# A change to a kernel

A Trainium2 kernel in raw Bass. Each change is traced through the code before it is run; then its result is given, and at the end why.

## The inputs

From the reference program:

~~~python
D_MODEL = 1024
BATCH = 1
SEQ = 1024
DEPTH = 1
CHUNK = 64
N_BRANCH = 3
BRANCH_WIDTH = D_MODEL // 2
POOL_WINDOWS = (2, 4, 8, 16)
N_POOL_GROUPS = len(POOL_WINDOWS)
POOL_GROUP = BRANCH_WIDTH // N_POOL_GROUPS
CONV_K = 3
SB_HEAD_DIM = 64
SB_HEADS = BRANCH_WIDTH // SB_HEAD_DIM
Q_BLOCK = 128
RMS_EPS = 1e-6
IN_SIZES = (BRANCH_WIDTH,) * 10 + (N_BRANCH * D_MODEL,)
N_IN = sum(IN_SIZES)
GRID_W = 64
CTX_LEN = 256
MLA_HEADS = 8
MLA_Q_RANK = 256
MLA_KV_RANK = 256
MLA_NOPE = 64
MLA_ROPE = 32
MLA_V = 64
MLA_SCALE = (MLA_NOPE + MLA_ROPE) ** -0.5
RET_HEADS = 4
RET_DK = 128
RET_DV = 128
RET_CHUNK = 128
D_FF = 2816
CONV_WIDTH = 3
ROPE_BASE = 10000.0
EPS = 1e-6
MLA_WIDTH = MLA_HEADS * MLA_V
RET_WIDTH = RET_HEADS * RET_DV
MIX_WIDTH = MLA_WIDTH + RET_WIDTH
IN_SIZES_2 = (MLA_Q_RANK, MLA_KV_RANK, MLA_ROPE, RET_HEADS * RET_DK, RET_HEADS * RET_DK, RET_WIDTH, RET_WIDTH)
IN_SPLITS = tuple(int(v) for v in np.cumsum(IN_SIZES_2)[:-1])
def setup_inputs(seed=0):
    out = dict(first_inputs(seed))
    for name, value in second_inputs(seed + 1).items():
        if name != "x":
            out[name + "_2"] = value
    return out
def setup_inputs(seed=0):
    import zlib
    import numpy as np
    out = dict(_drawn_inputs(seed))
    spreads = {}
    factors = {'conv_b': 8.0,
     'ctx_2': 3.283,
     'c_ctx_2': 2.7,
     'b_ada_2': 3.52,
     'g_norm1_2': 8.0,
     'g_q_2': 8.0,
     'w_uq_2': 5.086,
     'g_kv_2': 8.0,
     'g_ret_2': 8.0,
     'g_norm2_2': 8.0,
     'conv_b_2': 8.0,
     'g_final_2': 2.827}
    for name, (base, spread) in spreads.items():
        noise = np.random.default_rng([zlib.crc32(name.encode()), seed]).standard_normal(out[name].shape)
        drawn = base * np.exp(spread * noise) if base else spread * noise
        out[name] = __import__('jax').numpy.asarray(drawn.astype(out[name].dtype))
    for name, factor in factors.items():
        out[name] = (out[name] * factor).astype(out[name].dtype)
    return out
~~~

## The kernel

This version passes the check below. Parts that the changes do not touch are left out, as marked.

~~~python
from contextlib import ExitStack, contextmanager
import numpy as np
import concourse.bass as bass
from concourse import mybir
F32 = mybir.dt.float32
F32R = mybir.dt.float32r
ACT = mybir.ActivationFunctionType
ALU = mybir.AluOpType
AX = mybir.AxisListType
P = 128
S = 1024
CTX = 256
SC = S + CTX
# ... lines 14 to 16 left out
BT = W // P
NCH = S // 512
UNIT = 1024
EPS = 1e-6
POOL_WINDOWS = (2, 4, 8, 16)
HD = 64
PAIRS = BT
MLA_SCALE = 96.0 ** -0.5
RET_SCALE = 128.0 ** -0.5
RH = 4
NC = S // P
NCC = CTX // P
# ... lines 29 to 66 left out
def rope_tables():
# ... lines 68 to 75 left out
    half = []
# ... lines 77 to 81 left out
    mla = np.zeros((P, S))
# ... lines 83 to 85 left out
class At:
    def __init__(self, base, per=0, i=None):
        self.base, self.per, self.i = base, per, i
# ... lines 89 to 96 left out
    def half(self, extra=0):
        return self.base // 2 + extra if self.i is None else (self.per // 2) * self.i + (self.base // 2 + extra)
class Chain:
    def __init__(self, eng, sem):
        self.eng, self.sem, self.n, self.i, self.per, self.start = eng, sem, 0, None, 0, 0
    def value(self):
        return self.n if self.i is None else self.per * self.i + self.n
    def __call__(self, ins):
        self.n += 1
        ins.then_inc(self.sem, 1)
        self.eng.wait_ge(self.sem, self.value())
    @contextmanager
    def body(self, i, per, times):
        self.i, self.per, self.start = i, per, self.n
        yield
        assert self.n - self.start == per, f"{self.n - self.start} steps in a body of {per}"
        self.i, self.n = None, self.start + per * times
class Core:
    pass
STAGES = (
    ("sb", PAIRS, 4, 4),
    ("merge_sb", 2, 6, 8),
    ("pool", 2, 6, 6),
    ("merge_pool", 2, 6, 8),
    ("conv", BT, 4, 4),
    ("merge_conv", 2, 6, 8),
# ... lines 123 to 129 stand in the diff
    ("down", 1, 2, 8),
)
FIRST_UNIT, FIRST_TILE, _u, _t = {}, {}, 0, 2
for _name, _steps, _units, _tiles in STAGES:
    FIRST_UNIT[_name], FIRST_TILE[_name] = _u, _t
    _u, _t = _u + _steps * _units, _t + _steps * _tiles
NUNITS = _u
ADA = 4
ADA_STEP, _u = {}, 0
for _name, _steps, _, _ in STAGES:
    if _name in ("merge_sb", "pool", "merge_pool", "conv", "merge_conv"):
        ADA_STEP[_name] = _u
        _u += _steps
assert ADA * _u == 6 * DT
BLOCKS = [(qc, kb, a, max(0, kb - 4 * qc) * P)
# ... lines 145 to 150 stand in the diff
        with nc.sbuf_tensor(name, shape, dt) as t:
            return t
    with nc.sbuf_tensor(f"{name}_before", [P, int(kb * 256)], F32):
        with nc.sbuf_tensor(name, shape, dt) as t:
            pass
    return t
def lay_out(nc, ctx):
# ... lines 158 to 160 left out
    k.raw = place(nc, "weights_raw", 16, [P, 2, UNIT], F32)
# ... lines 162 to 170 left out
    k.idle = place(nc, "idle", 33.75, [P, 4], F32)
    B = 34
# ... lines 173 to 178 left out
    T = B + 96
# ... lines 180 to 209 left out
    k.py = place(nc, "pool_y", T2 + 24, [P, S], F32)
# ... lines 211 to 221 left out
    k.kpe = place(nc, "key_rotated", 148, [P, SC], F32)
# ... lines 223 to 231 left out
    k.kz = [[place(nc, f"ret_k_tokens_{d}_{p}", 148 + 10 * n + 5 * m, [P, NC + NCC, P], F32R)
             for m, p in enumerate(("hi", "lo"))] for n, d in enumerate(("fwd", "bwd"))]
    k.st = [[place(nc, f"ret_states_{d}_{p}", 148 + 10 * n + 5 * m, [P, NC, P], F32R)
             for m, p in enumerate(("hi", "lo"))] for n, d in enumerate(("fwd", "bwd"))]
    k.rvt = [place(nc, f"ret_v_tokens_{p}", 168 + 5 * m, [P, NC + NCC, P], F32R) for m, p in enumerate(("hi", "lo"))]
    k.rkf = [place(nc, f"ret_k_features_{p}", 178 + 4 * m, [P, S], F32R) for m, p in enumerate(("hi", "lo"))]
    k.rqf = [place(nc, f"ret_q_then_scores_{p}", 186 + 4 * m, [P, S], F32R) for m, p in enumerate(("hi", "lo"))]
    k.rxf = [place(nc, f"ret_q_decayed_{p}", 194 + 4 * m, [P, S], F32R) for m, p in enumerate(("hi", "lo"))]
    k.dec = place(nc, "ret_decays", 202, [P, 5, P], F32)
    k.zeta = place(nc, "ret_zeta", 204.5, [P, 4], F32)
    k.lg = place(nc, "log_gamma", 204.6875, [P, 4 * RH], F32)
    k.cqn = [place(nc, f"latent_q_{p}", 34 + 8 * m, [P, 2, S], F32R) for m, p in enumerate(("hi", "lo"))]
# ... lines 244 to 261 stand in the diff
    k.fg = place(nc, "ff_g", 170, [P, 2, S], F32)
    k.fs = place(nc, "ff_silu", 178, [P, S], F32)
    k.ps = ctx.enter_context(nc.psum_tensor("psum", [P, 8 * 512], F32))
    k.sems = {}
    def sem(name):
        if name not in k.sems:
            k.sems[name] = ctx.enter_context(nc.semaphore(name))
        return k.sems[name]
    k.sem = sem
    k.T, k.B = T, B
    k.x_ready = lambda eng, c: eng.wait_ge(sem(f"x_loaded{c // 512}"), 16)
    return k
def tile_bank(slot):
    return 1536 * slot
def one(t, i):
    return t[:, bass.ds(i, 1), :].rearrange("p a n -> p (a n)")
def f32(ap):
    return ap.bitcast(F32)
def three(pe, out, lhs, rhs, start, stop, loose=False, first=None):
    (lh, ll), (rh, rl) = lhs, rhs
    mm = pe.matmul(out, lh, rh, start=start, stop=False, skip_group_check=loose)
    if first is not None:
        mm.then_inc(first, 1)
    pe.matmul(out, lh, rl, start=False, stop=False, skip_group_check=loose)
    return pe.matmul(out, ll, rh, start=False, stop=stop, skip_group_check=loose)
def gemm_tile(k, pe, tile, unit, lhs, rhs, depth, width=S, new_unit=True, ready=None, by_chunk=False):
    if new_unit:
        pe.wait_ge(k.sem("weights_split"), unit.value(1))
    pe.wait_ge(k.sem(f"tile_read{tile.slot}"), tile.half(0))
    c0 = tile_bank(tile.slot)
    first = k.sem("unit_started") if new_unit else None
    chunks = [(c, min(512, width - c)) for c in range(0, width, 512)]
    if by_chunk:
        for n, (c, w) in enumerate(chunks):
            for i in range(depth):
                ready(i, n)
                mm = three(pe, k.ps[:, c0 + c:c0 + c + w], lhs(i), rhs(i, c, w), i == 0, i == depth - 1, first=first)
                first = None
        mm.then_inc(k.sem("tile_done"), 1)
        return
    for i in range(depth):
        if ready is not None:
            ready(i, 0)
        for c, w in chunks:
            (lh, ll), (rh, rl) = lhs(i), rhs(i, c, w)
            mm = pe.matmul(k.ps[:, c0 + c:c0 + c + w], lh, rh, start=i == 0, stop=False)
            if first is not None:
                mm.then_inc(first, 1)
                first = None
            pe.matmul(k.ps[:, c0 + c:c0 + c + w], lh, rl, start=False, stop=False)
        for c, w in chunks:
            (lh, ll), (rh, rl) = lhs(i), rhs(i, c, w)
            mm = pe.matmul(k.ps[:, c0 + c:c0 + c + w], ll, rh, start=False, stop=i == depth - 1)
    mm.then_inc(k.sem("tile_done"), 1)
def unit_block(k, slot, stride=P, base=0):
    return lambda i: (k.wh[:, slot, base + i * stride:base + i * stride + P],
                      k.wl[:, slot, base + i * stride:base + i * stride + P])
def act_of(h, l):
    return lambda i, c, w: (h[:, i, c:c + w], l[:, i, c:c + w])
def full_gemm(k, pe, tile, unit, **how):
    gemm_tile(k, pe, tile, unit, unit_block(k, unit.slot), act_of(k.hh, k.hl), DT, **how)
def ada_load(k, act, a, stage, i, j):
# ... lines 324 to 326 left out
    src = a.w_ada[n] if isinstance(n, int) else a.w_ada[bass.ds(n, 1)].rearrange("a p n -> (a p) n")
    act.dma_start(k.adaw[:, :], src).then_inc(k.sem("ada_loaded"), 16)
def ada_product(k, pe, stage, i, j):
# ... lines 330 to 333 left out
    for t in range(DT):
        mm = pe.matmul(k.ps[:, 3072 + 2 * j:3074 + 2 * j], k.adaw[:, P * t:P * t + P], k.scf[:, 2 * t:2 * t + 2],
                       start=t == 0, stop=t == DT - 1)
    mm.then_inc(k.sem("ada_used"), 1)
def ada_store(k, dve, stage, i):
    s = ADA_STEP[stage]
    dve.wait_ge(k.sem("ada_used"), ADA * i + (ADA * s + ADA + 1))
    dve.tensor_copy(k.mod[:, bass.ds(ADA * i + ADA * s, ADA), :],
                    k.ps[:, 3072:3072 + 2 * ADA].rearrange("p (t n) -> p t n", n=2)).then_inc(k.sem("ada_read"), 1)
def bank(k, tile, width=S, c=0):
    b = tile_bank(tile.slot) + c
    return k.ps[:, b:b + width]
def wait_tile(k, eng, tile):
    eng.wait_ge(k.sem("tile_done"), tile.value(-1))
def read_tile(k, ins, tile):
    return ins.then_inc(k.sem(f"tile_read{tile.slot}"), 1)
def at_stage(stage, what, i, j):
# ... lines 351 to 362 stand in the diff
    if last // 2 > first // 2:
        with sp.Fori(first // 2, last // 2) as r:
            for s in range(2):
                load(s, 2 * r + s, 2 * r + (s - 1))
    if last % 2 and last > first:
        load(0, last - 1, last - 2)
def split_unit(k, pool, s, loaded, ready, started):
    pool.wait_ge(k.sem(f"raw_loaded{s}"), loaded)
    if started is not None:
        pool.wait_ge(k.sem("unit_started"), started)
    pool.tensor_tensor(k.wh[:, s, :], k.raw[:, s, :], k.one32[:, 0:1].to_broadcast([P, UNIT]), ALU.mult
                       ).then_inc(k.sem("weights_hi"), 1)
    pool.wait_ge(k.sem("weights_hi"), ready)
    pool.tensor_tensor(k.wl[:, s, :], k.raw[:, s, :], f32(k.wh[:, s, :]), ALU.subtract
                       ).then_inc(k.sem("weights_split"), 1)
def split_weights(k, pool, first, last):
    if first % 2:
        split_unit(k, pool, 1, 16 * (first // 2) + 16, first + 1, first)
        first += 1
    with pool.Fori(first // 2, last // 2) as r:
        for s in range(2):
            split_unit(k, pool, s, 16 * r + 16, 2 * r + (s + 1), 2 * r + s)
    if last % 2:
        split_unit(k, pool, 0, 16 * (last // 2) + 16, last, last - 1)
# ... lines 387 to 396 left out
def square_scalar(k, act, n, src, c0, w, first, behind=0):
# ... lines 398 to 406 left out
    act.activation(dst, src, ACT.Square).then_inc(k.sem("square_done"), 1)
    n.q += 1
def square_add(k, eng, n, c0, w, first):
# ... lines 410 to 412 left out
    eng.wait_ge(k.sem("square_done"), n.q)
# ... lines 414 to 424 left out
def stat_root_scalar(k, act, n, chunks, features):
    for c0, w in chunks:
# ... lines 427 to 429 left out
        act.activation(k.root[:, :w], k.ps[:, 3072 + 512 * (n.c % 2):3072 + 512 * (n.c % 2) + w], ACT.Sqrt,
                       bias=EPS, scale=1.0 / features).then_inc(k.sem("stat_root"), 1)
# ... lines 432 to 457 left out
def apply_vector(k, dve, ap, src, gain, c0, w=512):
# ... lines 459 to 463 left out
def apply_scalar(k, act, ap, hi, bias=None, w=512):
# ... lines 465 to 469 left out
        act.activation(t, t, ACT.Identity, bias=bias).then_inc(k.sem("normed_biased"), 1)
        act.wait_ge(k.sem("normed_biased"), ap.biased)
    act.activation(hi, t, ACT.Copy).then_inc(k.sem("normed_hi"), 1)
def apply_low(k, pool, ap, hi, lo, w=512):
# ... lines 474 to 478 left out
def sb_tensor(k, pe):
    with pe.Fori(0, PAIRS) as i:
# ... lines 481 to 484 left out
        for t in range(NC):
            mm = pe.transpose(k.ps[:, 3072 + P * t:3072 + P * t + P], k.vy[:, P * t:P * t + P],
                              k.const[:, CONSTS["ident"]:CONSTS["ident"] + P])
        mm.then_inc(k.sem("sb_v_turned"), 1)
        for slot in range(2):
            last = at_stage("sb", "tile", i, 2 + slot)
            pe.wait_ge(k.sem(f"tile_read{last.slot}"), last.half(1))
        pe.wait_ge(k.sem("sb_v_split"), i + 1)
        for step in range(NB + LAG_OUT):
# ... lines 494 to 505 left out
            if 0 <= n < NB:
                qc, kb, a, off = BLOCKS[n]
                b = 3072 + 512 * a
                head = kb == 4 * qc + 3
# ... lines 510 to 537 left out
        def tile(j):
            t = at_stage("sb", "tile", i, j)
            wait_tile(k, act, t)
            return bank(k, t)
# ... lines 542 to 548 left out
        for step in range(NB + 6):
# ... lines 550 to 580 left out
    for step in range(2, NB + 6):
# ... lines 582 to 597 left out
        for j, (hi, lo, scale) in enumerate(((k.qh, k.ql, HD ** -0.5), (k.kh, k.kl, 1.0))):
# ... lines 599 to 605 left out
        for step in range(NB + LAG_OUT):
# ... lines 607 to 774 left out
        src, bufs, d = k.pv, [k.pa, k.pb], 1
# ... lines 776 to 886 left out
    for j, (first, v, g) in enumerate(((DT, 0, "g1"), (DT, 1, "g1"), (4 * DT, 0, "g2"))):
# ... lines 888 to 969 left out
    for j, width in enumerate(LATENTS):
        if j == 2:
            pe.wait_ge(k.sem("ctx_split"), 1)
        h2_gemm(k, pe, at_stage("latents", "tile", 0, j), at_stage("latents", "unit", 0, j), width,
                ready=None if j else ready, by_chunk=j == 0)
# ... lines 975 to 982 left out
        t = at_stage("latents", "tile", 0, j)
# ... lines 984 to 1020 left out
    t = at_stage("latents", "tile", 0, 4)
# ... lines 1022 to 1029 left out
RK, RV, RQ, RKT, RVT, RSC, RG, RDF, RDB, RO, RM, RVAR = range(12)
def ret_tensor(k, pe):
    ident = k.const[:, CONSTS["ident"]:CONSTS["ident"] + P]
# ... lines 1033 to 1037 left out
    with pe.Fori(0, RH) as i:
# ... lines 1039 to 1043 left out
        for j, width in ((RK, SC), (RV, SC), (RQ, S)):
            h2_gemm(k, pe, tile(j), at_stage("ret", "unit", i, j), width)
        for j, src, ready in ((RKT, k.rk, "ret_k_roped"), (RVT, k.rv, None)):
# ... lines 1047 to 1054 left out
            mm.then_inc(k.sem("tile_done"), 1)
# ... lines 1056 to 1059 left out
        mm.then_inc(k.sem("tile_done"), 1)
# ... lines 1061 to 1069 left out
            mm.then_inc(k.sem("tile_done"), 1)
# ... lines 1071 to 1081 left out
        mm.then_inc(k.sem("tile_done"), 1)
        for n, (j, pair) in enumerate(((RM, k.rxf), (RVAR, k.rkf))):
            b = begin(j)
            pe.wait_ge(k.sem("ret_stat_split"), 2 * i + (n + 1))
            for c in range(NCH):
                s = slice(512 * c, 512 * c + 512)
                pe.matmul(k.ps[:, b + 512 * c:b + 512 * c + 512], k.ones[:, :], pair[0][:, s], start=True, stop=False)
                mm = pe.matmul(k.ps[:, b + 512 * c:b + 512 * c + 512], k.ones[:, :], pair[1][:, s], start=False, stop=True)
            mm.then_inc(k.sem("tile_done"), 1)
def ret_scalar(k, act, a, ch):
# ... lines 1092 to 1096 left out
    with act.Fori(0, RH) as i, ch.body(i, 1, RH):
        tile = lambda j: at_stage("ret", "tile", i, j)
        lf, lb = k.lg[:, bass.ds(i, 1)], k.lg[:, bass.ds(i + RH, 1)]
        for src, dst, s in ((C("fwd"), k.dec[:, 0, :], lf), (C("bwd"), k.dec[:, 1, :], lb),
                            (C("xf"), k.dec[:, 3, :], lf), (C("xb"), k.dec[:, 4, :], lb),
                            (C("zf", 1), k.zeta[:, 0:1], lf), (C("zb", 1), k.zeta[:, 1:2], lb)):
# ... lines 1103 to 1114 left out
        for d in range(2):
            act.activation(k.kz[d][0][:, :, :], bank(k, tile(RKT), SC).rearrange("p (c n) -> p c n", n=P), ACT.Copy,
                           scale=k.zeta[:, 2 + d:3 + d]).then_inc(k.sem("ret_kz_hi"), 1)
# ... lines 1118 to 1137 left out
        read_tile(k, act.activation(k.rs[:, :, :], bank(k, tile(RVAR)).rearrange("p (c n) -> p c n", n=P), ACT.Sqrt,
                                    bias=EPS, scale=1.0 / P), tile(RVAR))
        act.wait_ge(k.sem("ret_out"), i + 1)
        act.dma_start(a.o_store[:, bass.ds(i + BT, 1), :].rearrange("p a n -> p (a n)"), k.rq[:, :]
                      ).then_inc(k.sem("ret_stored"), 16)
        act.wait_ge(k.sem("ret_stored"), 16 * i + 16)
        ch(act.activation(k.idle[:, 1:2], k.idle[:, 1:2], ACT.Copy))
def ret_vector(k, dve, ch):
# ... lines 1146 to 1149 left out
        ps = bank(k, t)
# ... lines 1151 to 1160 left out
    with dve.Fori(0, RH) as i, ch.body(i, PER, RH):
# ... lines 1162 to 1174 left out
        for d in range(2):
            dve.wait_ge(k.sem("ret_kz_hi"), 2 * i + 2)
            ins = dve.scalar_tensor_tensor(k.kz[d][1][:, :, :], kt, k.zeta[:, 2 + d:3 + d], f32(k.kz[d][0][:, :, :]),
# ... lines 1178 to 1191 left out
        dve.wait_ge(k.sem(f"tile_read{t.slot}"), t.half(1))
        for d, (j, x) in enumerate(((RDF, k.rxf), (RDB, k.rkf))):
# ... lines 1194 to 1198 left out
            dve.tensor_tensor(x[1][:, :], buf, f32(x[0][:, :]), ALU.subtract).then_inc(k.sem("ret_decayed_split"), 1)
# ... lines 1200 to 1202 left out
            order = list(range(NC)) if d == 0 else list(range(NC - 1, -1, -1))
# ... lines 1204 to 1207 left out
            for p, c in zip(order, order[1:]):
                ins = dve.scalar_tensor_tensor(k.rs[:, c, :], k.rs[:, p, :], g, inc(p), ALU.mult, ALU.add)
# ... lines 1210 to 1213 left out
            dve.wait_ge(k.sem(f"tile_read{t.slot}"), t.half(1))
# ... lines 1215 to 1219 left out
        dve.tensor_tensor(k.rxf[1][:, :], k.rq[:, :], f32(k.rxf[0][:, :]), ALU.subtract).then_inc(k.sem("ret_stat_split"), 1)
# ... lines 1221 to 1223 left out
        dve.wait_ge(k.sem(f"tile_read{t.slot}"), t.half(1))
        ch(dve.tensor_tensor(k.rv[:, 0:S], k.rt[:, :], k.rt[:, :], ALU.mult))
        dve.wait_ge(k.sem("ret_stat_hi"), 2 * i + 2)
        dve.tensor_tensor(k.rkf[1][:, :], k.rv[:, 0:S], f32(k.rkf[0][:, :]), ALU.subtract).then_inc(k.sem("ret_stat_split"), 1)
        t = tile(RVAR)
        dve.wait_ge(k.sem(f"tile_read{t.slot}"), t.half(1))
# ... lines 1230 to 1234 left out
        dve.wait_ge(k.sem("ret_stored"), 16 * i + 16)
def latents_back_sync(k, sp, a):
    t = at_stage("ret", "tile", RH - 1, RG)
    wait_tile(k, sp, t)
    sp.wait_ge(k.sem("latents_stored"), 48)
    for dst, src, name in ((k.cqr[:, :, :], a.cq_store, "cq"), (k.ckvr[:, :, :], a.ckv_store, "ckv"),
                           (k.kpr[64:96, :], a.kpe_store, "kpe")):
        sp.dma_start(dst, src).then_inc(k.sem(f"{name}_back"), 16)
# ... lines 1243 to 1249 stand in the diff
            pool.wait_ge(k.sem("latents_split"), n)
        one = k.one32[:, 0:1] if rows == P else k.one32[64:96, 0:1]
        pool.tensor_tensor(hi, src, one.to_broadcast([rows, w]), ALU.mult).then_inc(k.sem("latents_hi"), 1)
        pool.wait_ge(k.sem("latents_hi"), n + 1)
# ... lines 1254 to 1421 stand in the diff
        act.wait_ge(k.sem(f"o_back{i // 2 * 2}"), 16)
        act.activation(k.hh[:, i, :], k.outr[:, i, :], ACT.Copy).then_inc(k.sem("o_hi"), 1)
    for j in range(DT):
# ... lines 1425 to 1428 left out
    for c in range(NCH):
        for i in range(DT):
            apply_scalar(k, act, ap, k.hh[:, i, 512 * c:512 * c + 512], bias=k.mod[:, 3 * DT + i, 0:1])
def out2_vector(k, dve, n, ap):
    for m, i in enumerate(O_ORDER):
        dve.wait_ge(k.sem("o_hi"), m + 1)
        dve.tensor_tensor(k.hl[:, i, :], k.outr[:, i, :], f32(k.hh[:, i, :]), ALU.subtract).then_inc(k.sem("o_split"), 1)
    dve.wait_ge(k.sem("x1_back"), 16)
    for j in range(DT):
        t = at_stage("out2", "tile", 0, j)
        wait_tile(k, dve, t)
        dve.scalar_tensor_tensor(k.x[:, j, :], bank(k, t), k.mod[:, 2 * DT + j, 0:1], k.x[:, j, :],
                                 ALU.mult, ALU.add).then_inc(k.sem("x2_done"), 1)
# ... lines 1442 to 1458 left out
def up_tensor(k, pe, stage, i, ready=None):
# ... lines 1460 to 1467 left out
def up_scalar(k, act, stage, i, step):
    if stage == "ffn":
        act.wait_ge(k.sem("ff_split"), 2 * step)
# ... lines 1471 to 1516 left out
    up_tensor(k, pe, "up0", 0, ready)
# ... lines 1518 to 1525 left out
    split_scalar(k, act, 0, at_stage("up0", "tile", 0, 3))
# ... lines 1527 to 1542 left out
def end_vector(k, dve, n):
    for j in range(DT):
        t = at_stage("down", "tile", 0, j)
        wait_tile(k, dve, t)
        dve.scalar_tensor_tensor(k.x[:, j, :], bank(k, t), k.mod[:, 5 * DT + j, 0:1], k.x[:, j, :],
                                 ALU.mult, ALU.add).then_inc(k.sem("x3_done"), 1)
# ... lines 1549 to 1560 left out
def end_sync(k, sp, a):
    for c in range(NCH):
        s = slice(512 * c, 512 * c + 512)
        for h in range(2):
            sp.wait_ge(k.sem("finished"), DT * c + 4 * h + 4)
            sp.dma_start(a.out[:, 4 * h:4 * h + 4, s], k.outr[:, 4 * h:4 * h + 4, s]).then_inc(k.sem("out_stored"), 16)
    sp.wait_ge(k.sem("out_stored"), 16 * 2 * NCH)
class Arrays:
    pass
def two_blocks_program(nc, stream, w_ada, x, context, params, consts, ret_table, mla_table, out):
    a = Arrays()
    a.w_ada, a.x, a.ctx, a.ret_table, a.mla_table, a.out, a.params, a.consts = w_ada, x, context, ret_table, mla_table, out, params, consts
# ... lines 1573 to 1576 left out
    a.o_store = nc.dram_tensor("o_store", (P, DT, S), F32).ap()
    with ExitStack() as ctx:
        k = lay_out(nc, ctx)
# ... lines 1580 to 1589 stand in the diff
            n, ap = Norms(), Applies()
            pool.wait_ge(k.sem("one32"), 1)
            split_unit(k, pool, 0, 16, 1, None)
            low_parts(k, pool, ap, k.hh, k.hl)
            n.pass_over(2 * DT, 2)
            sb_gpsimd(k, pool)
# ... lines 1596 to 1604 stand in the diff
        def _(act):
            ch = Chain(act, k.sem("scalar_steps"))
            n, ap = Norms(), Applies()
# ... lines 1608 to 1624 left out
        def _(dve):
# ... lines 1626 to 1644 left out
        def _(pe):
# ... lines 1646 to 1671 left out
def weight_stream(i):
# ... lines 1673 to 1691 left out
    kpe = w2[:, 512:544]
# ... lines 1693 to 1732 left out
def kernel(**inputs):
# ... lines 1734 to 1736 left out
    ret_table, mla_table = rope_tables()
# ... lines 1738 to 1748 left out
~~~

## The check

Each version is built for the chip and then run in the instruction-level simulator with its race detector on. The run must end, and the outputs must be finite and agree with the reference within bounds. A version can fail by a data race, a semaphore race, a deadlock, NaN or inf, wrong values, a read of memory that it has not written, or a refusal by the build. The simulator fills memory that was never written with NaN and refuses most reads of bytes that still belong to an earlier tile. The race detector takes semaphore waits and drains, with what follows from them, as order. Queue order serves between TensorE's matmuls and transposes, except in the row-tile case below; on another engine it does not order a compute instruction's write after an earlier compute instruction's read, whatever the distance. It also counts as data races, when nothing orders them, two engines on one PSUM bank and 32-partition quadrant, reads included; two matmuls from different row tiles of one tiling mode into one bank and quadrant; and two Pool instructions in which different Q7 cores both read or both write the same 16 partitions, the cores being counted from each operand's start partition. A wait on an engine's compute instruction covers its earlier compute instructions. Most reads of SBUF or PSUM bytes last written under another tensor's name are refused, padding included.

## Change 1, to the kernel above

~~~diff
--- before.py
+++ after.py
@@ -123,7 +123,9 @@
     ("out1", 1, DT, DT),
     ("latents", 1, 5, 5),
     ("ret", RH, 4, 12),
-    ("mla", PAIRS, 2, 36),
+    ("mla_first", 1, 1, 3),
+    ("mla", PAIRS - 1, 2, 38),
+    ("mla_last", 1, 1, 35),
     ("out2", 1, DT, DT),
     ("up0", 1, 4, 4),
     ("ffn", FT // 2 - 1, 6, 12),
@@ -145,6 +147,7 @@
           for qc in range(NCH) for kb in range(4 * qc + 3, -1, -1) for a in range(2)]
 NB = len(BLOCKS)
 NLOGIT, NEX = 7, 3
+NPROBS = 3
 NORMED = 3
 def place(nc, name, kb, shape, dt):
     if kb == 0:
@@ -244,18 +247,20 @@
     k.ckvn = [place(nc, f"latent_kv_{p}", 50 + 10 * m, [P, 2, SC], F32R) for m, p in enumerate(("hi", "lo"))]
     k.cqr = place(nc, "latent_q_back", 70, [P, 2, S], F32)
     k.ckvr = place(nc, "latent_kv_back", 78, [P, 2, SC], F32)
-    k.mk = [place(nc, f"mla_k_{p}", 88 + 5 * m, [P, SC], F32R) for m, p in enumerate(("hi", "lo"))]
-    k.mq = [place(nc, f"mla_q_{p}", 98 + 4 * m, [P, S], F32R) for m, p in enumerate(("hi", "lo"))]
-    k.mv = [place(nc, f"mla_v_{p}", 106 + 5 * m, [P, NC + NCC, P], F32R) for m, p in enumerate(("hi", "lo"))]
-    k.mvr = place(nc, "mla_v_raw", 116, [P, SC], F32)
-    k.mqf = place(nc, "mla_q_f32", 121, [P, S], F32)
-    k.mqt = place(nc, "mla_q_part", 125, [P, S], F32)
-    k.mtab = place(nc, "mla_table", 129, [P, S], F32)
+    k.mk = [[place(nc, f"mla_k{s}_{p}", (88, 103)[s] + 5 * m, [P, SC], F32R) for m, p in enumerate(("hi", "lo"))]
+            for s in range(2)]
     k.kpr = place(nc, "key_rotated_back", 98, [P, SC], F32)
+    k.mq = [[place(nc, f"mla_q{s}_{p}", (70, 124)[s] + 4 * m, [P, S], F32R) for m, p in enumerate(("hi", "lo"))]
+            for s in range(2)]
+    k.mvr = place(nc, "mla_v_raw", 78, [P, SC], F32)
+    k.mqf = place(nc, "mla_q_f32", 83, [P, S], F32)
+    k.mqt = place(nc, "mla_q_part", 98, [P, S], F32)
+    k.mv = [place(nc, f"mla_v_{p}", 114 + 5 * m, [P, NC + NCC, P], F32R) for m, p in enumerate(("hi", "lo"))]
+    k.mtab = place(nc, "mla_table", 132, [P, S], F32)
     k.pt = [place(nc, f"probs_turned_{p}", 138 + 20 * m, [P, 2, NC + NCC, 2 * P], F32R) for m, p in enumerate(("hi", "lo"))]
-    k.probs = place(nc, "probs", 183, [P, 2, SC], F32)
-    k.mo = place(nc, "mla_out", 193, [P, S], F32)
-    k.stat = place(nc, "softmax_stats", 197, [P, 4, 16], F32)
+    k.probs = place(nc, "scores_then_probs", 183, [P, NPROBS, SC], F32)
+    k.mo = place(nc, "mla_out", 198, [P, S], F32)
+    k.stat = place(nc, "softmax_stats", 202, [P, 4, 16], F32)
     k.fh = place(nc, "ff_hi", B + 64, [P, 2, S], F32R)
     k.fl = place(nc, "ff_lo", B + 72, [P, 2, S], F32R)
     k.fa = place(nc, "ff_a", 162, [P, 2, S], F32)
@@ -351,12 +356,14 @@
     first = (FIRST_UNIT if what == "unit" else FIRST_TILE)[stage]
     per = next(s[2 if what == "unit" else 3] for s in STAGES if s[0] == stage)
     return At(first + per * i + j) if isinstance(i, int) else At(first + j, per, i)
+def load_unit(k, sp, s, src, split):
+    if split is not None:
+        sp.wait_ge(k.sem("weights_split"), split)
+    sp.dma_start(k.raw[:, s, :], src).then_inc(k.sem(f"raw_loaded{s}"), 16)
 def load_weights(k, sp, stream, first, last):
     def load(s, u, split):
-        if split is not None:
-            sp.wait_ge(k.sem("weights_split"), split)
         src = stream[u] if isinstance(u, int) else stream[bass.ds(u, 1)].rearrange("a p n -> (a p) n")
-        sp.dma_start(k.raw[:, s, :], src).then_inc(k.sem(f"raw_loaded{s}"), 16)
+        load_unit(k, sp, s, src, split)
     while first < last and (first < 2 or first % 2):
         load(first % 2, first, first - 1 if first >= 2 else None)
         first += 1
@@ -1243,7 +1250,7 @@
 def latents_back_gpsimd(k, pool):
     pieces = [(k.cqr[:, j, :], [m[:, j, :] for m in k.cqn], "cq", S, P) for j in range(2)]
     pieces += [(k.ckvr[:, j, :], [m[:, j, :] for m in k.ckvn], "ckv", SC, P) for j in range(2)]
-    pieces += [(k.kpr[64:96, :], [m[64:96, :] for m in k.mk], "kpe", SC, 32)]
+    pieces += [(k.kpr[64:96, :], [m[64:96, :] for m in mk], "kpe", SC, 32) for mk in k.mk]
     for n, (src, (hi, lo), name, w, rows) in enumerate(pieces):
         pool.wait_ge(k.sem(f"{name}_back"), 16)
         if rows != P:
@@ -1254,168 +1261,226 @@
         pool.tensor_tensor(lo, src, f32(hi), ALU.subtract).then_inc(k.sem("latents_split"), 1)
     pool.wait_ge(k.sem("latents_split"), len(pieces))
 QB = S // P
-HEAD_ORDER = [("S", 0)]
-for _q in range(1, QB + 1):
-    HEAD_ORDER += ([("S", _q)] if _q < QB else []) + [("T", _q - 1)]
-    if _q % 2 == 1 and _q > 1:
-        HEAD_ORDER += [("O", _q // 2 - 1)]
-HEAD_ORDER += [("O", QB // 2 - 1)]
-_tile = {}
-for _what in HEAD_ORDER:
-    if _what[0] != "O":
-        _tile[_what] = 2 + len(_tile)
-HEAD_TILES = 2 + len(_tile)
+def pair_order(more):
+    order = []
+    for g in range(2 * QB + 2):
+        if g < 2 * QB:
+            order.append(("S", g))
+        if g >= 2:
+            order.append(("T", g - 2))
+        if g >= 4 and g % 2 == 0:
+            order.append(("O", (g - 4) // 2))
+        what = {3: "Q", 4: "K", 6: "V"}.get(g % QB) if g < 2 * QB else None
+        if what and (g < QB or more):
+            order.append((what, 1 if g < QB else 0))
+    return order + [("O", QB - 1)]
+def pair_tiles(order):
+    tiles = [w for w in order if w[0] != "O"]
+    return {w: n for n, w in enumerate(tiles)}
+FIRST_ORDER = [("Q", 0), ("K", 0), ("V", 0)]
+MLA_STAGES = (("mla_first", FIRST_ORDER), ("mla", pair_order(True)), ("mla_last", pair_order(False)))
+def mla_pairs(eng, step):
+    (first, o0), (mid, o1), (last, o2) = MLA_STAGES
+    step(first, o0, 0, -1)
+    with eng.Fori(0, PAIRS - 1) as i:
+        step(mid, o1, i, i)
+    step(last, o2, 0, PAIRS - 1)
+def head_count(pair, what, head):
+    return 1 if isinstance(pair, int) and pair < 0 else 2 * pair + (2 if head else 3)
 def mla_tensor(k, pe):
     ident = k.const[:, CONSTS["ident"]:CONSTS["ident"] + P]
-    pe.wait_ge(k.sem("latents_split"), 5)
-    with pe.Fori(0, PAIRS) as i:
-        for a in range(2):
-            tile = lambda j: at_stage("mla", "tile", i, HEAD_TILES * a + j)
-            for j, (x, width) in enumerate(((k.cqn, S), (k.ckvn, SC))):
-                u = at_stage("mla", "unit", i, a)
-                gemm_tile(k, pe, tile(j), u, unit_block(k, u.slot, base=2 * P * j), act_of(*x), 2, width,
-                          new_unit=j == 0)
-            t = tile(1)
-            pe.wait_ge(k.sem(f"tile_read{t.slot}"), t.half(1))
-            t = tile(0)
-            pe.wait_ge(k.sem(f"tile_read{t.slot}"), t.half(1))
-            for what, q in HEAD_ORDER:
-                if what == "S":
-                    t = tile(_tile[what, q])
-                    pe.wait_ge(k.sem(f"tile_read{t.slot}"), t.half(0))
-                    b = tile_bank(t.slot)
-                    for c in range(0, SC, 512):
-                        w = min(512, SC - c)
-                        mm = three(pe, k.ps[:, b + c:b + c + w],
-                                   (k.mq[0][0:96, P * q:P * q + P], k.mq[1][0:96, P * q:P * q + P]),
-                                   (k.mk[0][0:96, c:c + w], k.mk[1][0:96, c:c + w]), True, True)
-                    mm.then_inc(k.sem("tile_done"), 1)
-                    if q == 0:
-                        for c in range(NC + NCC):
-                            mm = pe.transpose(k.ps[:, 3072 + HD * c:3072 + HD * c + HD],
-                                              k.mvr[64:128, P * c:P * c + P], ident[64:128, 64:128])
-                        mm.then_inc(k.sem("mla_v_turned"), 1)
-                elif what == "T":
-                    t = tile(_tile[what, q])
-                    pe.wait_ge(k.sem(f"tile_read{t.slot}"), t.half(0))
-                    pe.wait_ge(k.sem("mla_probs"), 16 * i + (8 * a + q + 1))
-                    b = tile_bank(t.slot)
-                    for c in range(NC + NCC):
-                        mm = pe.transpose(k.ps[:, b + P * c:b + P * c + P], k.probs[:, q % 2, P * c:P * c + P], ident)
-                    mm.then_inc(k.sem("tile_done"), 1)
-                else:
-                    t = tile(_tile["T", 2 * q + 1])
-                    pe.wait_ge(k.sem(f"tile_read{t.slot}"), t.half(1))
-                    if q == 0:
-                        pe.wait_ge(k.sem("mla_v_split"), 2 * i + (a + 1))
-                    elif q >= 2:
-                        pe.wait_ge(k.sem("mla_out_read"), 8 * i + (4 * a + q - 1))
-                    b = 3072 + 512 * (q % 2)
-                    for c in range(NC + NCC):
-                        mm = three(pe, k.ps[:, b:b + 2 * P], (k.mv[0][:, c, :], k.mv[1][:, c, :]),
-                                   (k.pt[0][:, q % 2, c, :], k.pt[1][:, q % 2, c, :]), c == 0, c == NC + NCC - 1)
-                    mm.then_inc(k.sem("mla_out"), 1)
-            pe.wait_ge(k.sem("mla_out_read"), 8 * i + 4 * a + 4)
+    pe.wait_ge(k.sem("latents_split"), 6)
+    def step(stage, order, i, pair):
+        index = pair_tiles(order)
+        for what, g in order:
+            if what != "O":
+                t = at_stage(stage, "tile", i, index[what, g])
+                b = tile_bank(t.slot)
+            if what in "QK":
+                u = at_stage(stage, "unit", i, 0 if stage != "mla" or g else 1)
+                x, width = (k.cqn, S) if what == "Q" else (k.ckvn, SC)
+                gemm_tile(k, pe, t, u, unit_block(k, u.slot, base=0 if what == "Q" else 2 * P), act_of(*x), 2, width,
+                          new_unit=what == "Q")
+                continue
+            if what != "O":
+                pe.wait_ge(k.sem(f"tile_read{t.slot}"), t.half(0))
+            if what == "V":
+                pe.wait_ge(k.sem("mla_v_raw"), head_count(pair, what, g))
+                for c in range(NC + NCC):
+                    mm = pe.transpose(k.ps[:, b + HD * c:b + HD * c + HD], k.mvr[64:128, P * c:P * c + P],
+                                      ident[64:128, 64:128])
+                mm.then_inc(k.sem("tile_done"), 1)
+                continue
+            a, q = (g // QB, g % QB) if what != "O" else (g // (QB // 2), g % (QB // 2))
+            if what == "S":
+                if q == 0:
+                    pe.wait_ge(k.sem("mla_q_split"), 2 * pair + (a + 1))
+                    pe.wait_ge(k.sem("mla_k_split"), 2 * pair + (a + 1))
+                for c in range(0, SC, 512):
+                    w = min(512, SC - c)
+                    mm = three(pe, k.ps[:, b + c:b + c + w],
+                               (k.mq[a][0][0:96, P * q:P * q + P], k.mq[a][1][0:96, P * q:P * q + P]),
+                               (k.mk[a][0][0:96, c:c + w], k.mk[a][1][0:96, c:c + w]), True, True)
+                mm.then_inc(k.sem("tile_done"), 1)
+            elif what == "T":
+                pe.wait_ge(k.sem("mla_probs"), 16 * pair + (g + 1))
+                for c in range(NC + NCC):
+                    mm = pe.transpose(k.ps[:, b + P * c:b + P * c + P], k.probs[:, g % NPROBS, P * c:P * c + P], ident)
+                mm.then_inc(k.sem("tile_done"), 1)
+            else:
+                pe.wait_ge(k.sem("mla_probs_split"), 16 * pair + (2 * g + 2))
+                pe.wait_ge(k.sem("mla_out_read"), 8 * pair + (g + 1))
+                if q == 0:
+                    pe.wait_ge(k.sem("mla_v_split"), 2 * pair + (a + 1))
+                b = 3072 + 512 * (g % 2)
+                v = slice(HD * a, HD * a + HD)
+                for c in range(NC + NCC):
+                    mm = three(pe, k.ps[0:HD, b:b + 2 * P], (k.mv[0][:, c, v], k.mv[1][:, c, v]),
+                               (k.pt[0][:, g % 2, c, :], k.pt[1][:, g % 2, c, :]), c == 0, c == NC + NCC - 1)
+                mm.then_inc(k.sem("mla_out"), 1)
+    mla_pairs(pe, step)
+def turned(k, m, g):
+    return k.pt[m][:, (g // 2) % 2, :, P * (g % 2):P * (g % 2) + P]
 def mla_scalar(k, act, a):
     act.dma_start(k.mtab[:, :], a.mla_table).then_inc(k.sem("mtab_back"), 16)
-    act.wait_ge(k.sem("mla_v_cleared"), 2)
-    with act.Fori(0, PAIRS) as i:
-        for h in range(2):
-            tile = lambda j: at_stage("mla", "tile", i, HEAD_TILES * h + j)
-            wait_tile(k, act, tile(0))
-            act.activation(k.mqf[0:64, :], bank(k, tile(0))[0:64, :], ACT.Copy).then_inc(k.sem("mla_q_nope"), 1)
-            wait_tile(k, act, tile(1))
-            act.activation(k.mk[0][0:64, :], bank(k, tile(1), SC)[0:64, :], ACT.Copy).then_inc(k.sem("mla_k_hi"), 1)
-            act.activation(k.mvr[64:128, :], bank(k, tile(1), SC)[64:128, :], ACT.Copy).then_inc(k.sem("mla_v_raw"), 1)
-            act.wait_ge(k.sem("mla_q_roped"), 2 * i + (h + 1))
-            act.activation(k.mq[0][0:96, :], k.mqf[0:96, :], ACT.Copy).then_inc(k.sem("mla_q_hi"), 1)
-            act.wait_ge(k.sem("mla_v_turned"), 2 * i + (h + 1))
-            act.activation(k.mv[0][:, :, HD * h:HD * h + HD],
-                           k.ps[:, 3072:3072 + 10 * HD].rearrange("p (c n) -> p c n", n=HD), ACT.Copy
-                           ).then_inc(k.sem("mla_v_hi"), 1)
-            for what, q in HEAD_ORDER:
-                n = 8 * h + q
-                if what == "S":
-                    t = tile(_tile[what, q])
-                    act.wait_ge(k.sem("mla_max"), 16 * i + (n + 1))
-                    read_tile(k, act.activation(k.probs[:, q % 2, :], bank(k, t, SC), ACT.Exp, scale=MLA_SCALE,
-                                                bias=k.stat[:, 1, n:n + 1], accum_out=k.stat[:, 2, n:n + 1]), t)
-                elif what == "T":
-                    t = tile(_tile[what, q])
-                    wait_tile(k, act, t)
-                    if q >= 4 and q % 2 == 0:
-                        act.wait_ge(k.sem("mla_out"), 8 * i + (4 * h + (q // 2 - 1)))
-                    act.activation(k.pt[0][:, (q // 2) % 2, :, P * (q % 2):P * (q % 2) + P],
-                                   bank(k, t, SC).rearrange("p (c n) -> p c n", n=P), ACT.Copy
-                                   ).then_inc(k.sem("mla_probs_hi"), 1)
-        act.wait_ge(k.sem("mla_out_read"), 8 * i + 8)
-        act.dma_start(a.o_store[:, bass.ds(i, 1), :].rearrange("p a n -> p (a n)"), k.mo[:, :]
-                      ).then_inc(k.sem("mla_stored"), 16)
+    def step(stage, order, i, pair):
+        index = pair_tiles(order)
+        for what, g in order:
+            if what == "O":
+                continue
+            t = at_stage(stage, "tile", i, index[what, g])
+            if what == "Q":
+                wait_tile(k, act, t)
+                act.activation(k.mqf[0:64, :], bank(k, t)[0:64, :], ACT.Copy).then_inc(k.sem("mla_q_nope"), 1)
+            elif what == "K":
+                act.wait_ge(k.sem("mla_q_roped"), head_count(pair, what, g))
+                act.activation(k.mq[g][0][0:96, :], k.mqf[0:96, :], ACT.Copy).then_inc(k.sem("mla_q_hi"), 1)
+                wait_tile(k, act, t)
+                act.activation(k.mvr[64:128, :], bank(k, t, SC)[64:128, :], ACT.Copy).then_inc(k.sem("mla_v_raw"), 1)
+                act.activation(k.mk[g][0][0:64, :], bank(k, t, SC)[0:64, :], ACT.Copy).then_inc(k.sem("mla_k_hi"), 1)
+            elif what == "V":
+                wait_tile(k, act, t)
+                act.activation(k.mv[0][:, :, HD * g:HD * g + HD],
+                               bank(k, t, 10 * HD).rearrange("p (c n) -> p c n", n=HD), ACT.Copy
+                               ).then_inc(k.sem("mla_v_hi"), 1)
+            elif what == "S":
+                if g >= NPROBS:
+                    wait_tile(k, act, at_stage(stage, "tile", i, index["T", g - NPROBS]))
+                wait_tile(k, act, t)
+                read_tile(k, act.activation(k.probs[:, g % NPROBS, :], bank(k, t, SC), ACT.Copy), t)
+                if g < 2:
+                    mla_exp(k, act, pair, g)
+            else:
+                wait_tile(k, act, t)
+                if g >= 4 and g % 2 == 0:
+                    act.wait_ge(k.sem("mla_out"), 8 * pair + (g // 2 - 1))
+                act.activation(turned(k, 0, g), bank(k, t, SC).rearrange("p (c n) -> p c n", n=P), ACT.Copy
+                               ).then_inc(k.sem("mla_probs_hi"), 1)
+                if g + 2 < 2 * QB:
+                    mla_exp(k, act, pair, g + 2)
+    mla_pairs(act, step)
+def mla_exp(k, act, pair, g):
+    p = k.probs[:, g % NPROBS, :]
+    act.wait_ge(k.sem("mla_max"), 16 * pair + (g + 1))
+    act.activation(p, p, ACT.Exp, scale=MLA_SCALE, bias=k.stat[:, 1, g:g + 1], accum_out=k.stat[:, 2, g:g + 1]
+                   ).then_inc(k.sem("mla_exp"), 1)
 def mla_vector(k, dve, ch):
-    for m in k.mv:
-        dve.memset(f32(m[:, :, :]), 0.0).then_inc(k.sem("mla_v_cleared"), 1)
+    dve.memset(k.idle[:, 0:1], 0.0).then_inc(k.sem("mla_out_read"), 2)
+    dve.memset(k.idle[:, 2:3], 0.0).then_inc(k.sem("mla_stored"), 1)
     dve.wait_ge(k.sem("mtab_back"), 16)
-    with dve.Fori(0, PAIRS) as i, ch.body(i, 2 + 32, PAIRS):
-        for h in range(2):
-            tile = lambda j: at_stage("mla", "tile", i, HEAD_TILES * h + j)
-            t = tile(0)
-            wait_tile(k, dve, t)
-            dve.wait_ge(k.sem("mla_q_nope"), 2 * i + (h + 1))
-            dve.tensor_tensor(k.mqf[64:96, :], k.mtab[64:96, :], bank(k, t)[64:96, :], ALU.mult
-                              ).then_inc(k.sem("mla_q_cos"), 1)
-            read_q = dve.tensor_tensor(k.mqt[64:96, :], k.mtab[96:128, :], bank(k, t)[96:128, :], ALU.mult)
-            ch(read_q)
-            dve.wait_ge(k.sem("mla_q_cos"), 2 * i + (h + 1))
-            dve.tensor_tensor(k.mqf[64:96, :], k.mqf[64:96, :], k.mqt[64:96, :], ALU.add).then_inc(k.sem("mla_q_roped"), 1)
-            dve.wait_ge(k.sem("mla_q_roped"), 2 * i + (h + 1))
-            t1 = tile(1)
-            dve.wait_ge(k.sem("mla_v_raw"), 2 * i + (h + 1))
-            read_tile(k, dve.tensor_tensor(k.mk[1][0:64, :], bank(k, t1, SC)[0:64, :], f32(k.mk[0][0:64, :]),
-                                           ALU.subtract), t1)
-            dve.wait_ge(k.sem("mla_q_hi"), 2 * i + (h + 1))
-            read_tile(k, dve.tensor_tensor(k.mq[1][0:96, :], k.mqf[0:96, :], f32(k.mq[0][0:96, :]), ALU.subtract), t)
-            dve.wait_ge(k.sem("mla_v_hi"), 2 * i + (h + 1))
-            dve.tensor_tensor(k.mv[1][:, :, HD * h:HD * h + HD],
-                              k.ps[:, 3072:3072 + 10 * HD].rearrange("p (c n) -> p c n", n=HD),
-                              f32(k.mv[0][:, :, HD * h:HD * h + HD]), ALU.subtract).then_inc(k.sem("mla_v_split"), 1)
-            def normalise(q):
-                n = 8 * h + q
-                t = tile(_tile["S", q])
+    def step(stage, order, i, pair):
+        index = pair_tiles(order)
+        def normalise(g):
+            p = k.probs[:, g % NPROBS, :]
+            dve.wait_ge(k.sem("mla_exp"), 16 * pair + (g + 1))
+            dve.reciprocal(k.stat[:, 3, g:g + 1], k.stat[:, 2, g:g + 1]).then_inc(k.sem("mla_share"), 1)
+            dve.wait_ge(k.sem("mla_share"), 16 * pair + (g + 1))
+            dve.tensor_scalar(p, p, k.stat[:, 3, g:g + 1], None, ALU.mult).then_inc(k.sem("mla_probs"), 1)
+        def out(m):
+            dve.wait_ge(k.sem("mla_out"), 8 * pair + (m + 1))
+            if m == 0:
+                dve.wait_ge(k.sem("mla_stored"), 16 * pair + 1)
+            r = slice(HD * (m // 4), HD * (m // 4) + HD)
+            b, q = 3072 + 512 * (m % 2), m % 4
+            dve.tensor_copy(k.mo[r, 2 * P * q:2 * P * q + 2 * P], k.ps[0:HD, b:b + 2 * P]
+                            ).then_inc(k.sem("mla_out_read"), 1)
+        due = None
+        for what, g in order:
+            if what == "O":
+                if g == QB - 1:
+                    if due is not None:
+                        out(due)
+                    out(g)
+                else:
+                    due = g
+                continue
+            t = at_stage(stage, "tile", i, index[what, g])
+            heads = head_count(pair, what, g)
+            if what == "Q":
+                wait_tile(k, dve, t)
+                dve.wait_ge(k.sem("mla_q_nope"), heads)
+                if not (isinstance(pair, int) and pair < 0):
+                    dve.wait_ge(k.sem("mla_q_split"), heads - 1)
+                dve.tensor_tensor(k.mqf[64:96, :], k.mtab[64:96, :], bank(k, t)[64:96, :], ALU.mult
+                                  ).then_inc(k.sem("mla_q_cos"), 1)
+                read_tile(k, dve.tensor_tensor(k.mqt[64:96, :], k.mtab[96:128, :], bank(k, t)[96:128, :], ALU.mult), t)
+                dve.wait_ge(k.sem("mla_q_cos"), heads)
                 dve.wait_ge(k.sem(f"tile_read{t.slot}"), t.half(1))
-                ch(dve.reciprocal(k.stat[:, 3, n:n + 1], k.stat[:, 2, n:n + 1]))
-                dve.tensor_scalar(k.probs[:, q % 2, :], k.probs[:, q % 2, :], k.stat[:, 3, n:n + 1], None, ALU.mult
-                                  ).then_inc(k.sem("mla_probs"), 1)
-            for what, q in HEAD_ORDER:
-                n = 8 * h + q
-                if what == "S":
-                    t = tile(_tile[what, q])
-                    wait_tile(k, dve, t)
-                    ch(dve.tensor_reduce(k.stat[:, 0, n:n + 1], bank(k, t, SC), AX.X, ALU.max))
-                    dve.tensor_scalar(k.stat[:, 1, n:n + 1], k.stat[:, 0, n:n + 1], -MLA_SCALE, None, ALU.mult
-                                      ).then_inc(k.sem("mla_max"), 1)
-                elif what == "T":
-                    t2 = tile(_tile[what, q])
-                    dve.wait_ge(k.sem("mla_probs_hi"), 16 * i + (n + 1))
-                    ins = dve.tensor_tensor(k.pt[1][:, (q // 2) % 2, :, P * (q % 2):P * (q % 2) + P],
-                                            bank(k, t2, SC).rearrange("p (c n) -> p c n", n=P),
-                                            f32(k.pt[0][:, (q // 2) % 2, :, P * (q % 2):P * (q % 2) + P]), ALU.subtract)
-                    read_tile(k, ins, t2)
-                    if q == QB - 2:
-                        normalise(QB - 1)
-                else:
-                    dve.wait_ge(k.sem("mla_out"), 8 * i + (4 * h + q + 1))
-                    b = 3072 + 512 * (q % 2)
-                    r = slice(HD * h, HD * h + HD)
-                    dve.tensor_copy(k.mo[r, 2 * P * q:2 * P * q + 2 * P], k.ps[r, b:b + 2 * P]
-                                    ).then_inc(k.sem("mla_out_read"), 1)
-                if what == "S" and q:
-                    normalise(q - 1)
-        dve.wait_ge(k.sem("mla_stored"), 16 * i + 16)
+                dve.tensor_tensor(k.mqf[64:96, :], k.mqf[64:96, :], k.mqt[64:96, :], ALU.add
+                                  ).then_inc(k.sem("mla_q_roped"), 1)
+            elif what == "K":
+                dve.wait_ge(k.sem("mla_q_hi"), heads)
+                dve.tensor_tensor(k.mq[g][1][0:96, :], k.mqf[0:96, :], f32(k.mq[g][0][0:96, :]), ALU.subtract
+                                  ).then_inc(k.sem("mla_q_split"), 1)
+                dve.wait_ge(k.sem("mla_k_hi"), heads)
+                dve.tensor_tensor(k.mk[g][1][0:64, :], bank(k, t, SC)[0:64, :], f32(k.mk[g][0][0:64, :]),
+                                  ALU.subtract).then_inc(k.sem("mla_k_split"), 1)
+                dve.wait_ge(k.sem("mla_k_split"), heads)
+                read_tile(k, dve.memset(k.idle[:, 0:1], 0.0), t)
+            elif what == "V":
+                v = slice(HD * g, HD * g + HD)
+                dve.wait_ge(k.sem("mla_v_hi"), heads)
+                dve.tensor_tensor(k.mv[1][:, :, v], bank(k, t, 10 * HD).rearrange("p (c n) -> p c n", n=HD),
+                                  f32(k.mv[0][:, :, v]), ALU.subtract).then_inc(k.sem("mla_v_split"), 1)
+                dve.wait_ge(k.sem("mla_v_split"), heads)
+                read_tile(k, dve.memset(k.idle[:, 0:1], 0.0), t)
+            elif what == "S":
+                if g:
+                    normalise(g - 1)
+                if due is not None:
+                    out(due)
+                    due = None
+                dve.wait_ge(k.sem(f"tile_read{t.slot}"), t.half(1))
+                dve.tensor_reduce(k.stat[:, 0, g:g + 1], k.probs[:, g % NPROBS, :], AX.X, ALU.max
+                                  ).then_inc(k.sem("mla_max_raw"), 1)
+                dve.wait_ge(k.sem("mla_max_raw"), 16 * pair + (g + 1))
+                dve.tensor_scalar(k.stat[:, 1, g:g + 1], k.stat[:, 0, g:g + 1], -MLA_SCALE, None, ALU.mult
+                                  ).then_inc(k.sem("mla_max"), 1)
+            else:
+                if g == 2 * QB - 2:
+                    normalise(2 * QB - 1)
+                dve.wait_ge(k.sem("mla_probs_hi"), 16 * pair + (g + 1))
+                dve.tensor_tensor(turned(k, 1, g), bank(k, t, SC).rearrange("p (c n) -> p c n", n=P),
+                                  f32(turned(k, 0, g)), ALU.subtract).then_inc(k.sem("mla_probs_split"), 1)
+                dve.wait_ge(k.sem("mla_probs_split"), 16 * pair + (g + 1))
+                read_tile(k, dve.memset(k.idle[:, 0:1], 0.0), t)
+    mla_pairs(dve, step)
+def mla_sync(k, sp, stream, a):
+    first = FIRST_UNIT["mla_first"] + 3
+    with sp.Fori(0, PAIRS) as i:
+        for n in range(2):
+            load_unit(k, sp, (first + n) % 2, stream[bass.ds(2 * i + (first + n), 1)].rearrange("a p n -> (a p) n"),
+                      2 * i + (first + n - 1))
+        sp.wait_ge(k.sem("mla_out_read"), 8 * i + 10)
+        sp.dma_start(a.o_store[:, bass.ds(i, 1), :].rearrange("p a n -> p (a n)"), k.mo[:, :]
+                     ).then_inc(k.sem("mla_stored"), 16)
+    return first + 2 * PAIRS
 O_ORDER = list(range(BT, DT)) + list(range(BT))
 def out2_scalar(k, act, a, n, ap):
+    act.wait_ge(k.sem("mla_out_read"), 8 * PAIRS + 2)
     for g in (BT, BT + 2, 0, 2):
         if g == 0:
-            act.wait_ge(k.sem("mla_stored"), 16 * PAIRS)
+            act.wait_ge(k.sem("mla_stored"), 16 * PAIRS + 1)
         act.dma_start(k.outr[:, g:g + 2, :], a.o_store[:, g:g + 2, :]).then_inc(k.sem(f"o_back{g}"), 16)
     act.dma_start(k.x[:, :, :], a.x1_store).then_inc(k.sem("x1_back"), 16)
     for i in O_ORDER:
@@ -1580,10 +1645,10 @@
         block = ctx.enter_context(nc.Block())
         @block.sync
         def _(sp):
-            mla = FIRST_UNIT["mla"]
+            mla = FIRST_UNIT["mla_first"]
             load_weights(k, sp, stream, 0, mla + 3)
             latents_back_sync(k, sp, a)
-            load_weights(k, sp, stream, mla + 3, NUNITS)
+            load_weights(k, sp, stream, mla_sync(k, sp, stream, a), NUNITS)
             end_sync(k, sp, a)
         @block.gpsimd
         def _(pool):
@@ -1596,9 +1661,9 @@
             split_weights(k, pool, FIRST_UNIT["merge_sb"] + 1, FIRST_UNIT["latents"] + 1)
             n.pass_over(2 * DT, 2)
             enter_gpsimd(k, pool, n, ap)
-            split_weights(k, pool, FIRST_UNIT["latents"] + 1, FIRST_UNIT["mla"] + 1)
+            split_weights(k, pool, FIRST_UNIT["latents"] + 1, FIRST_UNIT["mla_first"] + 1)
             latents_back_gpsimd(k, pool)
-            split_weights(k, pool, FIRST_UNIT["mla"] + 1, FIRST_UNIT["up0"] + 1)
+            split_weights(k, pool, FIRST_UNIT["mla_first"] + 1, FIRST_UNIT["up0"] + 1)
             low_parts(k, pool, ap, k.hh, k.hl)
             split_weights(k, pool, FIRST_UNIT["up0"] + 1, NUNITS)
         @block.scalar
~~~

### Trace

1. The diff, hunk by hunk.
 - STAGES: `mla` (4 × 2 units, 36 tiles) becomes `mla_first` (1, 3), `mla` (3 × 2 units, 38 tiles) and `mla_last` (1, 35). `NPROBS = 3` is new.
 - Layout: `mk`, `mq` doubled; `mvr`, `mqf`, `mqt`, `mv`, `mtab`, `probs`, `mo`, `stat` moved.
 - `load_unit` is factored out. `kpr` is split into both `mk` sets (six pieces).
 - The tensor, scalar and vector MLA programs are rewritten as a pipeline across heads. Semaphores `mla_q_split`, `mla_k_split`, `mla_exp`, `mla_share`, `mla_max_raw`, `mla_probs_split` are new; `mla_v_cleared`, `mla_v_turned` go.
 - `mla_sync` interleaves unit loads with the `mo` stores. `out2_scalar` has a new wait and a threshold of 65.
 - Block functions use the `mla_first` names.

2. Indices. Tiles before MLA: 2+16+16+12+16+16+16+8+5+48 = 155. So `mla_first` has 155–157, `mla` starts at 158, `mla_last` at 158+3·38 = 272, `out2` at 307. Formerly out2 began at 299, also odd, so slots keep parity, and 38 is even as `per // 2` needs. `pair_order(True)` has 16 S, 16 T and 6 of Q/K/V: 38. Without the next head it has 35. Units: MLA starts at 109, the loop has 110–115, the last 116, out2 117 as before. Q of head 1 takes j=0 and Q of the next head 0 takes j=1, giving 109, 110, 111, … 116 in head order.

3. Layout. `cqn` 34–50, `ckvn` 50–70, `mq0` 70–78, `mvr` 78–83, `mqf` 83–87, `mk0` 88–98, `mqt` 98–102, `mk1` 103–113, `mv` 114–124, `mq1` 124–132, `mtab` 132–136, `pt` 138–178, `probs` 183–198, `mo` 198–202, `stat` from 202. No two that are live together overlap. `mq0`, `mvr`, `mqf` and `mqt` lie over the reload buffers. Are those still being read? PE waits `latents_split` 6, which Pool raises after its last piece, and the first writers wait for tile 155. Closed.
 `mk1` is written by Pool after the RG tile of the last retention head, while retention still runs. The buffers of that region are in lines left out; whether 103–113 is free then cannot be fully read from them. The old `kpr` at 98–103 was already written at that point.
 `mtab` is loaded by ScalarE after `ret_stored`, which follows `ret_out`, so VectorE and PE are finished with retention's buffers.

4. Weight loads. `first` = 112. Iteration i loads 112+2i on slot 0 after split 111+2i, and 113+2i on slot 1 after 112+2i. It returns 120, even, which `load_weights` takes. Can this lock? Pair i needs 110+2i and 111+2i (pair 3 only 116), for i ≥ 1 loaded in iteration i−1 before its `mla_out_read` wait. Split of 111+2i needs unit 110+2i started, which is head 1 of pair i. At i=3, load 119 needs unit 117 split, which needs 116 started, in pair 3. No cycle. A unit's K product always precedes the next unit's Q, so `unit_started` still protects `wh` and `wl`.

5. First pipeline trips. PE order: S0, S1, S2, T0, S3, T1, Q1, S4, T2, O0, K1, S5, T3, S6, T4, O1, V1.
 - ScalarE copies S0, then waits `mla_max` 1. VectorE's S0 step raises it after `tile_read`.
 - T0 needs `mla_probs` 1, raised by `normalise(0)` in VectorE's S1 step after `mla_exp` 1.
 - ScalarE's T0 step runs exp(2), needing max 3 counts; VectorE's S2 step precedes its T0. `normalise(2)` is in S3, after that exp.
 - T2 (tile 166) needs Q1 (164) read, which VectorE does after `mla_q_nope`. T3 (169) needs K1 (167) read, after `mla_k_hi`. All are met by earlier steps.

6. The end of a pair. exp(15) is in ScalarE's T13 step, and max 16 comes from VectorE's S15 before T13. `normalise(15)` stands before VectorE's T14 wait, so T15 on PE is served. O6 asks for `mla_out_read` 8p+7 = 2+5 within the pair: outputs 0–4, with output 4 read in S13. O7 asks for 8p+8, with output 5 read in S15. O0 of the next pair asks for 8p+9, met by out(6). The deferred `due` is flushed at O7. No deadlock.

7. Reuse of `probs`. S(g) writes slot g%3 after the T(g−3) tile is done. For g<3, S of the next pair is behind T15 on PE, and its tile count is waited for. Does exp overwrite what VectorE still reduces? `mla_exp` waits `mla_max`, raised after the reduction. Does the stat column race? Each later pair's write follows `mla_exp` or `mla_max` chains that include the old read.

8. Reuse of Q, K, V. `mqf[0:64]` is rewritten after the Q tile; PE has already waited `mla_q_split` of the preceding head (S0 or S8), which covers VectorE's read. Rows 64:96 have the explicit `heads - 1` wait. `head_count` gives 1, 2, 3, … 8. `mk[0]` and `mq[0]` are rewritten after tile Q or K at g=11 or 12, past S7. `mv` columns 0:64 are rewritten after V at g=14, past O3; columns 64:128 at g=6, past the old O7. `mvr` is rewritten after K, past the previous V. `pt` slot 0 at T4 waits `mla_out` 1; at T0 of the next pair the tile is behind O6.

9. Was clearing `mv` needed? The old product used all 128 columns. The new one uses `mv[..][:, c, v]`, 64 written columns, into `ps[0:HD]`. VectorE moves PSUM partitions 0–63 to `mo` 64–127, quadrant aligned with one input. Both `mk` sets get rows 64:96 from Pool and 0:64 from the K step. No unwritten byte is read.

10. PSUM banks. Tiles use banks 0–2 and 3–5, outputs 6 and 7. S is read by ScalarE alone. In Q, K, V and T, VectorE waits for ScalarE's increment first. O(g) waits until out(g−2) is read. The removed head-end wait does not expose out2: its later statistics depend on VectorE work behind out(7).

11. The `idle` memsets that free tiles: each follows a wait on VectorE's own preceding instruction (`mla_k_split`, `mla_v_split`, `mla_probs_split`), so they signal completed reads and are ordered among themselves.

12. Semaphore seeds. `mla_out_read` starts with one increment of 2; `mla_stored` gets 1 from VectorE and then 16 per DMA. The Trainium skill (the DMA page) says a DMA semaphore should be dedicated and zero at first DMA use, and its overview says compute increments are 1. Is order or count lost? The first DMA follows `mla_out_read` 10, hence the seed; one DMA is in flight at a time; 16p+1 is met only by full increments. The arithmetic is sound. Whether a builder check objects to the seed is not shown.

13. Stores and out2. SP stores after 8i+10, all eight outputs plus the seed. Next pair's out(0) waits 16p+1. `out2_scalar` waits 34, then 65 before groups 0 and 2. Could an early `outr` load hit `mo`? The old code loaded groups 4–7 with the old `mo` (193–197) store still in flight. To miss it, their 16 KiB must end by 193, or start at 197 and exceed 208 KiB. So they likely miss 198–202.

14. Weighing. Counts, slots, reuse and progress close. What remains is the seeded semaphores and the unseen neighbours of 103–113. The riskiest new access is `mqf` being refilled for the next head during this one; `pe.wait_ge(k.sem("mla_q_split"), …)` at q == 0 and VectorE's `heads - 1` wait close it. The forecast is a pass.

Verdict before the run: it passes the check (chance of passing: 80 in 100).

### Result

The version passed the check.

## Why change 1 passed

A near version failed with a data race:

~~~text
RaceCondition: Single-core race (core 0)
WRITE(idle) without proper synchronization with prior op WRITE(idle) which is Activation instruction #873, but this WRITE is only synchronized with Activation instructions through #871.
Prior Instruction I-1795 : ACT Activation wait:S[ret_stored]>=R[Activation_tmp_1792] out=[dt.float32@idle_set+1:[[4, 128], [1, 1]]] in=[dt.float32@idle_set+1:[[4, 128], [1, 1]], 0, 1, 0] func=ActivationFunctionType.Copy  update:S[scalar_steps]++1
Current Instruction I-3939 : DVE Memset out=[dt.float32@idle_set+1:[[4, 128], [1, 1]]] mode=Const constant=0  update:S[mla_stored]++1
~~~

From that version to this one:

~~~diff
--- before.py
+++ after.py
@@ -1387,5 +1387,5 @@
 def mla_vector(k, dve, ch):
     dve.memset(k.idle[:, 0:1], 0.0).then_inc(k.sem("mla_out_read"), 2)
-    dve.memset(k.idle[:, 1:2], 0.0).then_inc(k.sem("mla_stored"), 1)
+    dve.memset(k.idle[:, 2:3], 0.0).then_inc(k.sem("mla_stored"), 1)
     dve.wait_ge(k.sem("mtab_back"), 16)
     def step(stage, order, i, pair):
~~~

The easiest place to break was the scratch write that seeds `mla_stored`. The last ScalarE step of each retention head is `ch(act.activation(k.idle[:, 1:2], k.idle[:, 1:2], ACT.Copy))`, issued after ScalarE's own wait on `ret_stored`. It increments only `scalar_steps`. VectorE ends its retention body with `dve.wait_ge(k.sem("ret_stored"), 16 * i + 16)`. That orders it after the store, but not after the Copy that follows. No printed VectorE line waits on `scalar_steps`.

In the near version the seed memset wrote `k.idle[:, 1:2]`. The message names that pair: the Copy (I-1795, Activation #873) and the DVE Memset (I-3939), which was synchronized with Activation only through #871.

This version writes `k.idle[:, 2:3]`, bytes that no other printed line touches. The other new memsets write column 0, which no printed ScalarE line touches. Their VectorE waits put them in order.

The deciding rule comes from the check's text and the message: writes by two engines to the same bytes need a semaphore path, and a wait on one event does not cover a later instruction. Disjoint fp32 columns in SBUF need no path. The seeds still count correctly: 8 outputs plus 2 give the 10 that SP awaits, and the stores give 16p + 1.

On a chip. No chip run of this version is shown, and a pass in the simulator leaves that open.

The trace in hindsight. The forecast was right. One detail of step 1 is false: it lists `probs` among the moved buffers, but the diff keeps it at 183 and changes only its name and its size. The trace did not examine what the near version broke, however. Step 11 treats the `idle` memsets as "ordered among themselves", which is true for column 0, but it never sets them against ScalarE's Copy on column 1. Step 12 weighs the seeds' counts and not the bytes their memsets write. Recounted: first tile 155, middle tiles from 158, last 272, out2 307, units 109 to 116, waits 34 and 65. All hold. The pass settles for the simulator step 12's doubt about a builder refusal and step 3's doubt about 103–113. Step 3 rested there on left-out lines, and step 13 inferred where `outr` lies.

To carry over. When a change adds a dummy write in SBUF only to raise a semaphore, list every engine's reads and writes of those scratch bytes and check that a wait or a drain covers the last ones, or, between two engines, that the fp32 columns are disjoint.
